# A change to a kernel

A Trainium2 kernel in raw Bass. Each change is traced through the code before it is run; then its result is given, and at the end why.

## The inputs

From the reference program:

~~~python
D_MODEL = 1024
BATCH = 1
SEQ = 512
DEPTH = 1
RET_HEADS = D_MODEL // 256
RET_QK_DIM = D_MODEL
RET_V_DIM = 2 * D_MODEL
RET_HEAD_QK = RET_QK_DIM // RET_HEADS
RET_HEAD_V = RET_V_DIM // RET_HEADS
RET_CHUNK = 128
ROPE_BASE = 10000.0
GN_EPS = 1e-5
CONV_DIM = D_MODEL
CONV_WIDTH = 31
LN_EPS = 1e-5
RMS_EPS = 1e-6
IN_SPLITS = (RET_QK_DIM, RET_QK_DIM, RET_V_DIM, RET_V_DIM, CONV_DIM, CONV_DIM, CONV_DIM, D_MODEL, D_MODEL)
IN_WIDTH = sum(IN_SPLITS)
MEM_LEN = 256
EPS = 1e-6
HEAD_DIM = 64
ATTN_WIDTH = D_MODEL // 2
ATTN_Q_HEADS = ATTN_WIDTH // HEAD_DIM
ATTN_KV_HEADS = 2
ATTN_REP = ATTN_Q_HEADS // ATTN_KV_HEADS
KV_WIDTH = ATTN_KV_HEADS * HEAD_DIM
WINDOW = 128
ATTN_BLOCK = 128
SGU_WIDTH = D_MODEL - ATTN_WIDTH
SGU_GROUP_DIM = 64
SGU_GROUPS = SGU_WIDTH // SGU_GROUP_DIM
SGU_CHUNK = 128
IN_WIDTH_2 = ATTN_WIDTH + 2 * KV_WIDTH + 2 * SGU_WIDTH
X_HEADS = 4
X_HEAD_DIM = D_MODEL // X_HEADS
N_GROUPS = 4
EXPERTS_PER_GROUP = 8
TOP_K = 2
MOE_BLOCK = 256
def setup_inputs(seed=0):
    out = dict(first_inputs(seed))
    for name, value in second_inputs(seed + 1).items():
        if name != "x":
            out[name + "_2"] = value
    return out
def setup_inputs(seed=0):
    import zlib
    import numpy as np
    out = dict(_drawn_inputs(seed))
    spreads = {}
    factors = {'conv_b': 4.25,
     'conv_ln_g': 4.19,
     'conv_ln_b': 8.0,
     'post_norm_g': 3.744,
     'q_norm_2': 2.953,
     'attn_sinks_2': 4.419,
     'sgu_norm_2': 4.14,
     'out_norm_sgu_2': 2.86,
     'norm_cross_2': 6.414,
     'norm_mem_2': 5.247,
     'cq_norm_2': 5.503,
     'ck_norm_2': 5.935,
     'norm_ffn_2': 8.0}
    for name, (base, spread) in spreads.items():
        noise = np.random.default_rng([zlib.crc32(name.encode()), seed]).standard_normal(out[name].shape)
        drawn = base * np.exp(spread * noise) if base else spread * noise
        out[name] = __import__('jax').numpy.asarray(drawn.astype(out[name].dtype))
    for name, factor in factors.items():
        out[name] = (out[name] * factor).astype(out[name].dtype)
    return out
~~~

## The kernel

This version passes the check below. Parts that the changes do not touch are left out, as marked.

~~~python
from contextlib import ExitStack
import concourse.bass as bass
import numpy as np
from concourse import mybir
P = 128
S = 512
D = 1024
MT = S // P
KT = D // P
HEADS, HQK, HV = 4, 256, 512
TAPS = 31
WIN_COLS = (1024, 1024, 2048, 2048, 1024, 1024, 1024, 1024, 1024)
# ... lines 13 to 15 left out
AH, AD = 8, 64
XH, XD = 4, 256
GROUPS, PER_GROUP = 4, 8
EXPERTS, FF = GROUPS * PER_GROUP, 512
SLOTS = 64
MAX_BLOCKS = EXPERTS + (2 * S - 1) // SLOTS + 1
RMS_EPS, GN_EPS, LN_EPS = 1e-6, 1e-5, 1e-5
NEG = -1e30
# ... lines 24 to 33 left out
def const_table():
# ... lines 35 to 38 left out
    first = np.where(np.arange(2 * P)[None, :] >= P, band, NEG)
    parts = [
# ... lines 41 to 67 left out
class Stage:
# ... lines 69 to 72 left out
    def place(self, k):
        return self.places[k]
    def before(self, k, i=0):
        b = self.places[k]
        return i * self.per[b] + (self.base[b] + self.places[:k].count(b))
def stages(n, plan):
    base, out = [0] * n, {}
    for name, uses, steps in plan:
        out[name] = st = Stage(base, uses)
        base = [b + steps * p for b, p in zip(base, st.per)]
    return out
class Chain:
    def __init__(self, eng, sem):
        self.eng, self.sem, self.base, self.count = eng, sem, 0, 0
# ... lines 87 to 89 left out
    def wait(self, but=0):
        self.eng.wait_ge(self.sem, self.base + (self.count - but))
# ... lines 92 to 103 left out
def head_banks(h):
    first, second = head_groups(h)
# ... lines 106 to 109 left out
BANK_PLAN = [
    ("hT", KT, 1), ("columns", 1, 1), ("mod", (1,), 1), ("conv", [CONV_BANKS[(k + 1) % 6] for k in range(5 * KT)], 1), ("hq0", GROUP_A, 1),
    *[stage for h in range(HEADS) for stage in head_banks(h)],
    *[(f"mix{n}", GROUP_A + GROUP_B, 1) for n in range(2)], ("mix2", GROUP_A, 1), ("gate", GROUP_B[2:], 1), ("mix2b", GROUP_B, 1),
# ... lines 114 to 119 left out
    ("h3T", [4 + t % 4 for t in range(KT)], 1), ("route", 8, 1), ("moe0", (0,), 1), ("moe_first", 4, 1),
    ("moe", 6, 1),
]
CHUNK_PLAN = [
    ("ada", 4, 1), ("conv", [(k + 1) % 3 for k in range(3 * KT)], 1), ("hq0", (1,), 1), *[(f"head{h}", (2, 0, 1), 1) for h in range(HEADS - 1)],
    (f"head{HEADS - 1}", (2, 0), 1),
# ... lines 126 to 132 stand in the diff
    first, chunk_of, ends = {}, [], {}
    def stage(name, per_chunk, last):
        first[name] = len(chunk_of)
# ... lines 136 to 138 left out
        ends.update({first[name] + p: fill for p, fill in last.items()})
# ... lines 140 to 149 left out
    used = [sum(1 for p in range(g % 4, g + 1, 4) if p not in ends) for g in range(len(chunk_of))]
    return first, chunk_of, ends, used
PIECE, PIECE_CHUNK, PIECE_FILLS, PIECE_USES = dense_pieces()
POOL_TAPS = 9
ROWS = TAPS + 3 + 5 + 3
FFN_COL = TAPS + 7
# ... lines 156 to 162 stand in the diff
            return ctx.enter_context(nc.sbuf_tensor(name, shape, dt))
        def sem(name):
            return ctx.enter_context(nc.semaphore(name))
        ring = sb("ring", [P, 3, 4096])
        const = sb("const", [P, CONSTS["freq"][1]])
        cols = sb("cols", [P, KT, ROWS])
# ... lines 169 to 177 stand in the diff
            lo, hi = CONSTS[name]
            return const[0:parts, lo:hi]
        ident = cst("ident")
        taken = [0]
        def carve(shape, at=None):
            n = int(np.prod(shape))
            lo = taken[0] if at is None else at
            assert lo + n <= ARENA, (lo, n)
            if at is None:
                taken[0] = lo + n
            v = arena[:, lo:lo + n]
            if len(shape) == 2:
                v = v.rearrange("p (a b) -> p a b", a=shape[0])
            if len(shape) == 3:
                v = v.rearrange("p (a b c) -> p a b c", a=shape[0], b=shape[1])
            return v
# ... lines 194 to 286 left out
        counts_over = carve([EXPERTS, S // SLOTS - 1])
        place_e = carve([MT, EXPERTS])
        e_tmp = carve([2 * MT, EXPERTS])
        slot_oh = carve([2 * MT, SLOTS])
# ... lines 291 to 293 left out
        h3T = carve([KT, S], at=expert_free)
        xg = carve([D])
        sg_h, t_h, hid = carve([FF]), carve([FF]), carve([FF])
# ... lines 297 to 302 stand in the diff
        assert taken[0] <= ARENA - MT * D
        top_i = sb("top_i", [P, MT, 8], U32)
        dest_i = sb("dest_i", [P, 3, 2 * MT], I32)
        slot_tok = sb("slot_tok", [SLOTS, 64], U32)
        idx = sb("idx", [SLOTS, 1], U32)
        idx_out = sb("idx_out", [SLOTS, 1], U32)
# ... lines 309 to 313 left out
        ps = ctx.enter_context(nc.psum_tensor("ps", [P, 8, 512], F32))
        bank_filled = [sem(f"bank{b}_filled") for b in range(8)]
        bank_drained = [sem(f"bank{b}_drained") for b in range(8)]
        weights_landed = [sem(f"weights{s}_landed") for s in range(3)]
        weights_used = [sem(f"weights{s}_used") for s in range(3)]
# ... lines 319 to 321 left out
        act_own, dve_own, dve_moe = (sem(n) for n in ("act_own", "dve_own", "dve_moe"))
# ... lines 323 to 354 left out
        y_low_ready, y_sum_ready = sem("y_low_ready"), sem("y_sum_ready")
        idx_ready, xg_in, xgT_hi, sg_h_ready, hid_ready, hidT_hi, y_added, y_blk_free = (sem(n) for n in (
# ... lines 357 to 365 stand in the diff
        block_w_ready, slot_w_ready, idx_out_ready = sem("block_w_ready"), sem("slot_w_ready"), sem("idx_out_ready")
        settled = sem("settled")
# ... lines 368 to 395 left out
        def piece_released(eng, g):
            if g in PIECE_FILLS:
                stage, k = PIECE_FILLS[g]
                eng.wait_ge(bank_filled[banks[stage].place(k)], banks[stage].before(k) + 1)
            else:
                eng.wait_ge(piece_used[g % 4], PIECE_USES[g])
        block = ctx.enter_context(nc.Block())
        @block.sync
        def _(sp):
            def chunk(stage, j, halves, i=0):
                st = chunks[stage]
                s, n = st.place(j), st.before(j, i)
                if not (isinstance(n, int) and n == 0):
                    sp.wait_ge(weights_used[s], n)
                for dst, src in halves(ring[:, s, :]):
                    sp.dma_start(dst, src).then_inc(weights_landed[s], 16)
# ... lines 412 to 419 left out
            sp.dma_start(c_col, a["c"][0].rearrange("(p t) -> p t", t=KT)).then_inc(c_in, 16)
# ... lines 421 to 441 left out
            for h in range(HEADS):
                chunk(f"head{h}", 0, lambda r: pair(r, w_in[:, :, OFF_V + h * HV:OFF_V + (h + 1) * HV]))
                chunk(f"head{h}", 1, lambda r: pair(r, w_in[:, :, OFF_Z + h * HV:OFF_Z + (h + 1) * HV]))
                if h:
                    sp.wait_ge(decay_used, h * MT)
                sp.dma_start(decay, a["decay"][h]).then_inc(decay_in, 16)
# ... lines 448 to 450 left out
            def mix_chunk(j):
                src = (w_ret[:, 0:KT], w_ret[:, KT:], w_conv)[j // 2]
                stage, use = ("mix", j) if j < 3 else ("mix_rest", j - 3)
                chunk(stage, use, lambda r: pair(r, src[:, :, j % 2 * 512:(j % 2 + 1) * 512]))
            def mix_gates(j):
                if j:
                    sp.wait_ge(gates_used, j)
                sp.dma_start(gates, gates_dram[j % 2 * 4:j % 2 * 4 + 4, :, j // 2, :].rearrange("t p n -> p t n")).then_inc(gates_in, 16)
            for j in range(3):
                mix_chunk(j)
            sp.wait_ge(gates_stored, (KT + 1) * 16)
            sp.wait_ge(retT_ready, HEADS * 4)
# ... lines 463 to 466 left out
            sp.wait_ge(actT_ready, 3 * KT)
            sp.dma_start(post_g, a["post_norm_g"].partition_broadcast(P)).then_inc(rows_in, 16)
            sp.dma_start(bada[0:1, :], a["b_ada"][:, 2 * D:]).then_inc(rows_in, 16)
# ... lines 470 to 481 left out
            sp.wait_ge(actT_ready, 5 * KT)
            for dst, v in ((qn_row, "q_norm_2"), (kn_row, "k_norm_2"), (sgun_row, "sgu_norm_2"), (sink_row, "attn_sinks_2")):
                sp.dma_start(dst, row(a[v]).partition_broadcast(P)).then_inc(gains_in, 16)
            sp.wait_ge(weights_used[2], chunks["moe"].before(2))
            sp.dma_start(sgu_w, a["sgu_w_2"].rearrange("g i j -> i g j")).then_inc(sguw_in, 16)
            project("out2", tiles(a["w_out_2"]))
            sp.wait_ge(actT_ready, 6 * KT)
            sp.dma_start(mem, a["mem_2"][0].rearrange("(m p) d -> p m d", p=P)).then_inc(mem_in, 16)
            for dst, v in ((cqn_row, "cq_norm_2"), (ckn_row, "ck_norm_2")):
                sp.dma_start(dst, row(a[v]).partition_broadcast(P)).then_inc(mem_in, 16)
            sp.dma_start(ffn_row, row(a["norm_ffn_2"]).partition_broadcast(P)).then_inc(ffn_in, 16)
            sp.dma_start(wr[:, :, 0:GROUPS], tiles(a["w_router_group_2"])).then_inc(ffn_in, 16)
            for g in range(GROUPS):
                lo = 8 + g * PER_GROUP
                sp.dma_start(wr[:, :, lo:lo + PER_GROUP], tiles(a["w_router_expert_2"][g])).then_inc(ffn_in, 16)
# ... lines 497 to 528 stand in the diff
        @block.tensor
        def _(pe):
            def landed(stage, j, i=0):
                st = chunks[stage]
                pe.wait_ge(weights_landed[st.place(j)], (st.before(j, i) + 1) * 32)
                return ring[:, st.place(j), :]
            def bank(stage, k, i=0):
                st = banks[stage]
                n = st.before(k, i)
                if not (isinstance(n, int) and n == 0):
                    pe.wait_ge(bank_drained[st.place(k)], n)
                return ps[:, st.place(k), :]
            def filled(stage, k, last):
                last.then_inc(bank_filled[banks[stage].place(k)], 1)
            def product(o, lhs, rhs):
                for k, (l, r) in enumerate(zip(lhs, rhs)):
                    mm = pe.matmul(o, l, r, start=(k == 0), stop=(k == len(lhs) - 1))
                return mm
            def turn(stage, k, pieces, n=P, i=0):
                o = bank(stage, k, i)
                pe.nop().then_inc(settled, 1)
                for q, piece in enumerate(pieces):
                    rows = piece.shape[0]
                    f = int(np.prod(piece.shape[1:]))
                    mm = pe.transpose(o[0:f, q * n:q * n + rows], piece, ident[0:rows, 0:rows])
                filled(stage, k, mm)
            def project(stage, srcT, mtiles, widths, rows_wait=None):
                k = 0
                for j, n in enumerate(widths):
                    r = landed(stage, j)
                    w = r[:, 0:KT * n].rearrange("p (k n) -> p k n", k=KT)
                    for m in range(mtiles):
                        o = bank(stage, k)
                        mm = product(o[:, 0:n], [srcT[:, t, m * P:(m + 1) * P] for t in range(KT)],
                                     [w[:, t, :] for t in range(KT)])
                        mm.then_inc(bank_filled[banks[stage].place(k)], 1)
                        k += 1
            def split_product(o, lhs, rhs, start, stop):
                pe.matmul(o, lhs[1], rhs[0], start=start, stop=False)
                pe.matmul(o, lhs[0], rhs[1], start=False, stop=False)
                return pe.matmul(o, lhs[0], rhs[0], start=False, stop=stop)
            def hi_lo(v):
                return [v[:, h] for h in range(2)]
# ... lines 572 to 577 left out
            def split_project(stage, widths, g, first_bank=0, ready=None):
                k = first_bank
                for n in widths:
                    ks = 1024 // n
                    for q in range(KT // ks):
                        w = split(g).rearrange("p h (k n) -> p h k n", k=ks)
                        for m in range(MT):
                            o = bank(stage, k + m) if q == 0 else ps[:, banks[stage].place(k + m), :]
                            for c in range(ks):
# ... lines 587 to 589 left out
                                mm = split_product(o[:, 0:n], hi_lo(actT[:, :, t, m * P:(m + 1) * P]),
# ... lines 591 to 607 left out
            for g in range(4):
                pe.wait_ge(ada_ready, g + 1)
                for c in range(4):
                    mm = product(o[:, 4 * g + c:4 * g + c + 1], [ada_sum[:, 2 * g + q, c * P:(c + 1) * P] for q in range(2)],
# ... lines 612 to 617 left out
            first = [(bank("conv", n), conv_weights(n)) for n in range(2)]
            for t in range(KT):
                pe.wait_ge(actT_ready, t + 1)
                for n, (o, w) in enumerate(first):
                    mm = conv_step(o, w, t)
# ... lines 623 to 718 left out
            for gp in range(4):
                o = bank("sgu", gp).rearrange("p (a c d) -> p a c d", a=2, c=MT)
                for c in range(2):
                    g = 2 * gp + c
                    mm = pe.matmul(o[:, c], sgu_wT[:, g, :], g_tok[:, :, g * AD:(g + 1) * AD], start=True, stop=True)
                filled("sgu", gp, mm)
            for n in range(MT):
# ... lines 726 to 732 left out
                for hd in range(AH):
# ... lines 734 to 736 left out
                    for w in halves:
                        mm = pe.matmul(o[:, hd * AD:(hd + 1) * AD], pT[:, 2 * hd + w, :],
# ... lines 739 to 761 left out
            for m in range(MT):
                for hp in range(2):
                    o = bank("xs", 2 * m + hp).rearrange("p (a k) -> p a k", a=2)
                    for c in range(2):
                        hd = 2 * hp + c
                        mm = product(o[:, c, :], [xqT[:, 2 * hd + q, m * P:(m + 1) * P] for q in range(2)],
# ... lines 768 to 779 left out
            def logits(t):
                pe.wait_ge(h3T_ready if t % 2 else h3T_even, t // 2 + 1)
                for m in range(MT):
                    o = ps[:, banks["route"].place(m), :] if t else bank("route", m)
                    mm = pe.matmul(o[:, 0:LOGITS], h3T[:, t, m * P:(m + 1) * P], wr[:, t, :], start=(t == 0), stop=(t == KT - 1))
# ... lines 785 to 796 left out
            mm = product(o[:, MT * EXPERTS:(MT + 1) * EXPERTS], [cst("ones")], [oh_before[:, MT, :]])
            filled("route", 4, mm)
            o = bank("route", 6)[0:SLOTS, 0:64]
            for q in range(2 * MT):
                if q % MT == 0:
                    pe.wait_ge(slot_oh_ready, q // MT + 1)
                mm = pe.matmul(o, slot_oh[:, q, :], block_oh[:, q, :], start=q == 0, stop=q == 2 * MT - 1)
            filled("route", 6, mm)
            pe.wait_ge(plan_col_ready, 1)
            filled("route", 5, pe.transpose(bank("route", 5)[0:1, 0:P], plan_col, ident))
            def turn_slots(stage, k, rows, n, i=0):
                o = bank(stage, k, i)
                pe.nop().then_inc(settled, 1)
                for q in range(n):
                    mm = pe.transpose(o[:, q * SLOTS:(q + 1) * SLOTS], rows[0:SLOTS, :].rearrange("s (p t) -> s t p", t=n)[:, q, :],
                                      ident[0:SLOTS, 0:SLOTS])
                filled(stage, k, mm)
            pe.wait_ge(plan_ready, 2)
            steps = pe.snap(pe.value_load(n_steps[0:1, 0:1], min_val=EXPERTS - 1, max_val=MAX_BLOCKS - 1))
            pe.wait_ge(xg_in, 16)
            turn_slots("moe0", 0, xg, KT)
# ... lines 818 to 835 stand in the diff
                st = banks["moe"]
                ys = [bank("moe", 4 + g, c) for g in range(2)]
# ... lines 838 to 854 stand in the diff
                                       [block_w[:, q, :] for q in range(2 * MT)]))
            turn_hidden("moe_first", 0)
            with pe.Fori(0, steps) as r:
                up("moe", r + 1, r)
                down(r)
                turn_hidden("moe", r + 1, r)
            down(steps)
        @block.scalar
        def _(act):
            own = Chain(act, act_own)
            def full(stage, k, i=0):
                st = banks[stage]
                act.wait_ge(bank_filled[st.place(k)], st.before(k, i) + 1)
                return ps[:, st.place(k), :]
            def drained(stage, k, ins):
                ins.then_inc(bank_drained[banks[stage].place(k)], 1)
            def release(stage, j):
                act.nop().then_inc(weights_used[chunks[stage].place(j)], 1)
            split_to = [0]
            def ahead(upto):
                for g in range(split_to[0], upto):
                    stage, j, k, _ = PIECE_CHUNK[g]
                    st = chunks[stage]
                    if k == 0:
                        act.wait_ge(weights_landed[st.place(j)], (st.before(j) + 1) * 32)
                    if g >= 4:
                        piece_released(act, g - 4)
                    act.copy(parts[:, g % 4, 0, :], ring[:, st.place(j), k * 1024:(k + 1) * 1024]).then_inc(dense_hi, 1)
                split_to[0] = max(upto, split_to[0])
            sets = [0]
            def roots(src, dst, eps_col, scale=1.0):
                sets[0] += 1
                act.wait_ge(ms_ready, sets[0])
                act.activation(dst, src, ACT.Sqrt, bias=eps[:, eps_col:eps_col + 1], scale=scale).then_inc(rms_ready, 1)
# ... lines 889 to 892 left out
            for v in per_feature:
                act.dma_start(colrows[at:at + v.shape[0], :], v).then_inc(cols_in, 16)
# ... lines 895 to 1062 left out
            for k in range(16):
# ... lines 1064 to 1066 left out
                dst, n = ((q_tok, 512), (kv_tok, 256), (u_tok, 512), (g_tok, 512))[j]
# ... lines 1068 to 1076 left out
            for n in range(MT):
                act.wait_ge(smax_ready, n + 1)
                half = 16 * (n % 2)
# ... lines 1080 to 1130 left out
            for k in range(8):
                take("xpT", k, xpT[:, k, :], done=xpT_ready)
# ... lines 1133 to 1139 left out
            for t in range(1, KT, 2):
                own(act.activation(h3T[:, t, :], full("h3T", t), ACT.Copy, scale=cols[:, t, FFN_COL:FFN_COL + 1]))
                own.wait()
# ... lines 1143 to 1158 stand in the diff
            act.wait_ge(gate_in, 2)
            act.activation(dl, dl, ACT.Exp).then_inc(gate_ready, 1)
            act.wait_ge(plan_ready, 2)
            steps = act.snap(act.value_load(n_steps[0:1, 0:1], min_val=EXPERTS - 1, max_val=MAX_BLOCKS - 1))
            def high_hidden(stage, i=0):
# ... lines 1164 to 1204 stand in the diff
            own = Chain(dve, dve_own)
            def full(stage, k, i=0):
                st = banks[stage]
                dve.wait_ge(bank_filled[st.place(k)], st.before(k, i) + 1)
                return ps[:, st.place(k), :]
            def drained(stage, k, ins):
                ins.then_inc(bank_drained[banks[stage].place(k)], 1)
            def mean_squares(srcs, dst, junk, ready_n=None):
                for m, s in enumerate(srcs):
                    own(dve.tensor_tensor_reduce(out=junk, in0=s, in1=s, scale=1.0, scalar=0.0, op0=ALU.mult,
                                                 op1=ALU.add, accum_out=dst[:, m:m + 1]))
# ... lines 1216 to 1273 left out
            def weigh_rows(stage, j, dst):
                st = chunks[stage]
# ... lines 1276 to 1488 left out
                        own(dve.tensor_tensor(gate_post[:, g * 512:(g + 1) * 512], full("gate", g),
                                              post_g[:, g * 512:(g + 1) * 512], ALU.mult))
# ... lines 1491 to 1713 left out
                own(dve.scalar_tensor_tensor(out=lg[:, m, :], in0=full("route", m)[:, 0:LOGITS], scalar=st_r[:, m:m + 1],
                                             in1=no_group, op0=ALU.mult, op1=ALU.add))
# ... lines 1716 to 1782 left out
            drained("route", 4, dve.nop())
# ... lines 1784 to 1812 left out
            own(dve.tensor_scalar(slot_tok[:, :], full("route", 6)[0:SLOTS, 0:64], float(SKIPPED),
                                  cst("last_row")[0:SLOTS, :], ALU.add, ALU.min))
            own.wait()
            drained("route", 6, dve.nop())
            dve.nop().then_inc(slots_ready, 1)
            own(dve.tensor_copy(plan_row[:, :], full("route", 5)[0:1, 0:P]))
            own.wait()
            drained("route", 5, dve.nop())
# ... lines 1821 to 1830 stand in the diff
            own.wait()
            own(dve.tensor_tensor(tden, tden, gsum, ALU.mult))
# ... lines 1833 to 1838 left out
            own.wait()
            dve.nop().then_inc(block_w_ready, 1)
# ... lines 1841 to 1849 stand in the diff
                drained(stage, 3, dve.tensor_tensor(hidT[:, :, 1, :], o, hidT[:, :, 0, :].bitcast(F32), ALU.subtract))
            def add_rows(c):
                dve.wait_ge(y_blk_free, c + 1)
                dve.wait_ge(y_low_ready, (c + 1) * 2)
                for g in range(2):
                    moe(dve.tensor_tensor(y_blk[0:SLOTS, g * 512:(g + 1) * 512], full("moe", 4 + g, c)[0:SLOTS, :],
                                          y_low[0:SLOTS, g * 512:(g + 1) * 512], ALU.add))
                moe.wait()
                for g in range(2):
                    drained("moe", 4 + g, dve.nop())
# ... lines 1860 to 1906 stand in the diff
            moe.count = 0
# ... lines 1908 to 1914 stand in the diff
            own = Chain(pool, pool_own)
            split_to = [0]
            def lows(upto):
                for g in range(split_to[0], upto):
                    stage, j, k, last = PIECE_CHUNK[g]
                    st = chunks[stage]
                    pool.wait_ge(dense_hi, g + 1)
                    pool.tensor_tensor(parts[:, g % 4, 1, :], ring[:, st.place(j), k * 1024:(k + 1) * 1024],
                                       parts[:, g % 4, 0, :].bitcast(F32), ALU.subtract).then_inc(dense_split, 1)
                    if last:
                        pool.wait_ge(dense_split, g + 1)
                        pool.nop().then_inc(weights_used[st.place(j)], 1)
# ... lines 1927 to 1939 left out
            for i in range(KT):
                lows(5 * i + 7)
                taps(i, 2, 5)
                lows(5 * i + 8)
# ... lines 1944 to 1954 stand in the diff
            pool.wait_ge(slots_ready, 1)
            def gather(b):
                pool.tensor_copy(idx[:, :], slot_tok[:, bass.ds(b, 1)]).then_inc(idx_ready, 1)
                pool.wait_ge(idx_ready, b + 1)
                pool.nop().then_inc(settled, 1)
                pool.indirect_dma_start(xg[0:SLOTS, :], None, h3_rows, bass.IndirectOffsetOnAxis(ap=idx[:, 0:1], axis=0),
                                        bounds_check=S - 1, oob_is_err=False).then_inc(xg_in, 16)
            def add_to_out(c):
                pool.wait_ge(y_sum_ready, c + 1)
                pool.tensor_copy(idx_out[:, :], slot_tok[:, bass.ds(c, 1)]).then_inc(idx_out_ready, 1)
                pool.wait_ge(idx_out_ready, c + 1)
                pool.nop().then_inc(settled, 1)
                pool.indirect_dma_start(out[0], bass.IndirectOffsetOnAxis(ap=idx_out[:, 0:1], axis=0), y_blk[0:SLOTS, :], None,
                                        bounds_check=S - 1, oob_is_err=False, compute_op=ALU.add).then_inc(y_added, 16)
# ... lines 1969 to 1971 left out
            def turned(stage, i=0):
                st = banks[stage]
                pool.wait_ge(bank_filled[st.place(0)], st.before(0, i))
# ... lines 1975 to 1994 stand in the diff
            add_to_out(steps)
_INS = ["x", "c", "positions", "w_ada", "b_ada", "pre_norm_g", "w_in", "conv_w", "conv_b", "conv_ln_g", "conv_ln_b",
# ... lines 1997 to 2012 left out
~~~

## The check

Each version is built for the chip and then run in the instruction-level simulator with its race detector on. The run must end, and the outputs must be finite and agree with the reference within bounds. A version can fail by a data race, a semaphore race, a deadlock, NaN or inf, wrong values, a read of memory that it has not written, or a refusal by the build. The simulator fills memory that was never written with NaN and refuses most reads of bytes that still belong to an earlier tile.

## Change 1, to the kernel above

~~~diff
--- before.py
+++ after.py
@@ -126,7 +126,6 @@
     ("mix", (1, 2, 0), 1), ("gate", (1, 2), 1), ("mix_rest", (0, 1, 2), 1), ("out", 2, 1), ("in2", (2, 0, 1, 0), 1),
     ("out2", 2, 1), ("xk", 2, 1), ("xv", 2, 1), ("xq", 2, 1), ("xout", 2, 1), ("moe", 3, 1),
 ]
-MOE_PIECES = [("moe_first", 8, 1), ("moe", 12, 1)]
 def mix_use(n, k):
     return ("mix2b", k - 4) if n == 2 and k >= 4 else (f"mix{n}", k)
 def dense_pieces():
@@ -156,7 +155,7 @@
 LOGITS = 8 + EXPERTS
 BLOCK2_COLS = 5
 def build(nc, a, out):
-    banks, chunks, pieces = stages(8, BANK_PLAN), stages(3, CHUNK_PLAN), stages(4, MOE_PIECES)
+    banks, chunks = stages(8, BANK_PLAN), stages(3, CHUNK_PLAN)
     ctx = ExitStack()
     with ctx:
         def sb(name, shape, dt=F32):
@@ -169,9 +168,13 @@
         sgub = sb("sgub", [P, 8])
         act_parts = sb("act_parts", [P, 2 * KT * S], F32R)
         actT = act_parts[:, :].rearrange("p (h t n) -> p h t n", h=2, t=KT)
-        xgT = act_parts[:, 0:2 * KT * SLOTS].rearrange("p (h t n) -> p h t n", h=2, t=KT)
+        xgT = act_parts[:, 0:2 * KT * SLOTS].rearrange("p (t h n) -> p t h n", h=2, t=KT)
         hidT = act_parts[:, 2 * KT * SLOTS:2 * (KT + 4) * SLOTS].rearrange("p (t h n) -> p t h n", h=2, t=4)
         parts = sb("parts", [P, 4, 2, 1024], F32R)
+        more_parts = act_parts[:, 2048:8192].rearrange("p (s h n) -> p s h n", s=3, h=2)
+        def piece_parts(n):
+            s = (n - 4) % 7
+            return parts[:, s] if s < 4 else more_parts[:, s - 4]
         small = sb("small", [P, 512])
         arena = sb("arena", [P, ARENA])
         def cst(name, parts=P):
@@ -297,6 +300,8 @@
         y_blk = carve([D])
         taken[0] = expert_free + KT * S
         y_low = carve([D])
+        xg_whole = carve([KT, 2, SLOTS])
+        twice = carve([SLOTS])
         block_w = block_oh
         slot_w = carve([64])
         assert taken[0] <= MT * D + 10 * D + 2 * XD + D
@@ -357,9 +362,10 @@
             "idx_ready", "xg_in", "xgT_hi_ready", "sg_h_ready", "hid_ready", "hidT_hi_ready", "y_added", "y_blk_free"))
         half_landed = [sem(f"expert_half{n}_landed") for n in range(6)]
         piece_hi = sem("piece_hi_ready")
-        piece_split = [sem(f"piece{n}_split") for n in range(12)]
+        piece_split = {n: sem(f"piece{n}_split") for n in range(4, 12)}
+        w1_half_used = sem("w1_half_used")
         piece_used = [sem(f"parts{n}_used") for n in range(4)]
-        moe_used = [sem(f"moe_parts{n}_used") for n in range(3)]
+        up_used, down_used = sem("up_pieces_used"), sem("down_pieces_used")
         dense_split = sem("dense_pieces_split")
         pool_own, actT_hi, h3T_ready = sem("pool_own"), sem("actT_hi_ready"), sem("h3T_ready")
         conv_stored, conv_back = sem("conv_stored"), sem("conv_back")
@@ -497,32 +503,50 @@
             for stage, w in (("xk", "w_ck_2"), ("xv", "w_cv_2"), ("xq", "w_cq_2"), ("xout", "w_co_2")):
                 project(stage, tiles(a[w]))
             experts_w = [a[n].rearrange("e (p t) f -> e p (t f)", p=P) for n in ("w1_2", "w3_2", "w2_2")]
-            def expert_weights(j, expert, before=None):
+            def expert_half(j, n, expert):
                 src = experts_w[j][bass.ds(expert, 1)].rearrange("o p n -> p (o n)")
+                sp.dma_start(ring[:, j, n * 2048:(n + 1) * 2048],
+                             src[:, n * 2048:(n + 1) * 2048]).then_inc(half_landed[2 * j + n], 16)
+            def split_half(j, n, expert, blocks):
+                for c in range(2):
+                    sp.wait_ge(piece_split[4 * j + 2 * n + c], blocks)
+                sp.nop().then_inc(settled, 1)
+                expert_half(j, n, expert)
+            def w1_first(expert, blocks):
+                sp.wait_ge(w1_half_used, blocks)
+                sp.nop().then_inc(settled, 1)
+                expert_half(0, 0, expert)
+            def w1_second(expert, stage, i=0):
+                st = banks[stage]
+                sp.wait_ge(bank_filled[st.place(1)], st.before(1, i) + 1)
+                sp.nop().then_inc(settled, 1)
+                expert_half(0, 1, expert)
+            for j in (1, 0, 2):
+                sp.wait_ge(weights_used[j], chunks["moe"].before(j))
                 for n in range(2):
-                    dst, half = ring[:, j, n * 2048:(n + 1) * 2048], src[:, n * 2048:(n + 1) * 2048]
-                    for c in range(2):
-                        if before is not None:
-                            sp.wait_ge(piece_split[4 * j + 2 * n + c], before)
-                    sp.dma_start(dst, half).then_inc(half_landed[2 * j + n], 16)
-            for j in (2, 0, 1):
-                sp.wait_ge(weights_used[j], chunks["moe"].before(j))
-                expert_weights(j, 0)
+                    expert_half(j, n, 0)
             sp.wait_ge(row_ready, 3 * MT)
             sp.dma_start(h3_rows.rearrange("(m p) d -> p m d", p=P), h3_tok).then_inc(h3_stored, 16)
             sp.dma_start(out_v, x).then_inc(out_done, 16)
-            for j in range(2):
-                expert_weights(j, 1, 1)
+            w1_first(1, 1)
+            for n in range(2):
+                split_half(1, n, 1, 1)
+            w1_second(1, "moe_first")
             sp.wait_ge(plan_ready, 2)
             steps = sp.snap(sp.value_load(n_steps[0:1, 0:1], min_val=EXPERTS - 1, max_val=MAX_BLOCKS - 1))
             def planned(b):
                 return sp.snap(sp.value_load(plan_row[0:1, bass.ds(b, 1)], min_val=0, max_val=EXPERTS - 1))
             with sp.Fori(0, sp.snap(steps - 1)) as r:
                 e, e_before = planned(r + 2), planned(r + 1)
-                for j in range(2):
-                    expert_weights(j, e, r + 2)
-                expert_weights(2, e_before, r + 1)
-            expert_weights(2, planned(steps), steps)
+                w1_first(e, r + 2)
+                for n in range(2):
+                    split_half(1, n, e, r + 2)
+                w1_second(e, "moe", r)
+                for n in range(2):
+                    split_half(2, n, e_before, r + 1)
+            e = planned(steps)
+            for n in range(2):
+                split_half(2, n, e, steps)
             sp.wait_ge(out_done, 16)
             sp.wait_ge(y_added, steps * 16 + 16)
             sp.nop().then_inc(settled, 1)
@@ -818,18 +842,28 @@
             def up(stage, b, i=0):
                 st = banks[stage]
                 pe.wait_ge(bank_drained[st.place(0)], st.before(0, i))
-                for j in range(2):
-                    o = bank(stage, 1 + j, i)[0:SLOTS, :]
-                    for n in range(4):
-                        pe.wait_ge(piece_split[4 * j + n], b + 1)
-                        for c in range(2):
-                            t = 2 * n + c
-                            mm = split_product(o, hi_lo(xgT[:, :, t, :]), hi_lo(parts[:, n, :, c * 512:(c + 1) * 512]),
-                                               t == 0, t == KT - 1)
-                        if n == 3:
-                            filled(stage, 1 + j, mm)
-                        else:
-                            mm.then_inc(moe_used[n], 1)
+                o = bank(stage, 1, i)
+                for t in range(KT):
+                    if t % 4 == 0:
+                        pe.wait_ge(half_landed[t // 4], (b + 1) * 16)
+                    mm = pe.matmul(o, xg_whole[:, t].rearrange("p h s -> p (h s)"), ring[:, 0, t * 512:(t + 1) * 512],
+                                   start=t == 0, stop=t == KT - 1)
+                    if t == 3:
+                        mm.then_inc(w1_half_used, 1)
+                filled(stage, 1, mm)
+                o = bank(stage, 2, i)
+                for n in range(4, 8):
+                    pe.wait_ge(piece_split[n], b + 1)
+                    w = piece_parts(n)
+                    for c in range(2):
+                        t = 2 * (n - 4) + c
+                        rows = xgT[:, t].rearrange("p h s -> p (h s)")
+                        pe.matmul(o, rows, w[:, 0, c * 512:(c + 1) * 512], start=t == 0, stop=False)
+                        mm = pe.matmul(o, rows, w[:, 1, c * 512:(c + 1) * 512], start=False, stop=t == KT - 1)
+                    if n == 7:
+                        filled(stage, 2, mm)
+                    else:
+                        mm.then_inc(up_used, 1)
                 pe.wait_ge(xg_in, (b + 2) * 16)
                 turn_slots(stage, 0, xg, KT, i)
             def down(c):
@@ -838,17 +872,23 @@
                 pe.wait_ge(bank_drained[st.place(3)], st.before(3, c))
                 for n in range(4):
                     pe.wait_ge(piece_split[8 + n], c + 1)
+                    w = piece_parts(8 + n)
                     for g in range(2):
                         rows = hidT[:, n].rearrange("p h s -> p (h s)")
-                        pe.matmul(ys[g], rows, parts[:, n, 0, g * 512:(g + 1) * 512], start=n == 0, stop=False)
-                        mm = pe.matmul(ys[g], rows, parts[:, n, 1, g * 512:(g + 1) * 512], start=False, stop=n == 3)
+                        pe.matmul(ys[g], rows, w[:, 0, g * 512:(g + 1) * 512], start=n == 0, stop=False)
+                        mm = pe.matmul(ys[g], rows, w[:, 1, g * 512:(g + 1) * 512], start=False, stop=n == 3)
                         if n == 3:
                             filled("moe", 4 + g, mm)
                     if n < 3:
-                        mm.then_inc(moe_used[n], 1)
+                        mm.then_inc(down_used, 1)
             def turn_hidden(stage, b, i=0):
                 pe.wait_ge(hid_ready, b + 1)
-                turn_slots(stage, 3, hid, 4, i)
+                o = bank(stage, 3, i)
+                pe.nop().then_inc(settled, 1)
+                for q in range(4):
+                    mm = pe.matmul(o[:, q * SLOTS:(q + 1) * SLOTS], hid.rearrange("s (p t) -> s t p", t=4)[:, q, :],
+                                   twice, start=True, stop=True)
+                filled(stage, 3, mm)
             up("moe_first", 0)
             pe.wait_ge(block_w_ready, 1)
             filled("route", 7, product(bank("route", 7)[0:SLOTS, 0:64], [slot_oh[:, q, :] for q in range(2 * MT)],
@@ -1143,16 +1183,15 @@
                 drained("h3T", t, act.nop())
                 act.nop().then_inc(h3T_ready, 1)
             def high(n, block, used=None, ends=None):
-                j = n // 4
-                act.wait_ge(half_landed[2 * j + n % 4 // 2], (block + 1) * 16)
+                act.wait_ge(half_landed[2 * (n // 4) + n % 4 // 2], (block + 1) * 16)
                 if ends is not None:
                     full(*ends)
                 elif used is not None:
-                    act.wait_ge(moe_used[n % 4], used)
-                act.copy(parts[:, n % 4, 0, :], ring[:, j, n % 4 * 1024:(n % 4 + 1) * 1024]).then_inc(piece_hi, 1)
+                    act.wait_ge(down_used if n in (8, 9, 10) else up_used, used)
+                act.copy(piece_parts(n)[:, 0, :], ring[:, n // 4, n % 4 * 1024:(n % 4 + 1) * 1024]).then_inc(piece_hi, 1)
             for g in range(len(PIECE_CHUNK) - 4, len(PIECE_CHUNK)):
                 piece_released(act, g)
-            for n in range(4):
+            for n in range(4, 8):
                 high(n, 0)
             act.wait_ge(gate_in, 1)
             act.activation(gexp, gexp, ACT.Exp).then_inc(gate_ready, 1)
@@ -1164,41 +1203,48 @@
                 o = full(stage, 3, i)
                 act.copy(hidT[:, :, 0, :], o[:, 0:4 * SLOTS].rearrange("p (t n) -> p t n", t=4)).then_inc(hidT_hi, 1)
             def high_rows(stage, k, i=0):
-                act.copy(xgT[:, 0].rearrange("p t n -> p (t n)"), full(stage, k, i)).then_inc(xgT_hi, 1)
-            def up(stage, b, first, i=0, ends=None):
-                for n in range(first, first + 3):
-                    high(n, b, used=pieces[stage].before(n, i))
-                high(first + 3, b, ends=ends)
-                if first == 4:
-                    act.activation(sg_h[0:SLOTS, :], full(stage, 1, i)[0:SLOTS, :], ACT.Sigmoid).then_inc(sg_h_ready, 1)
+                o = full(stage, k, i).rearrange("p (t n) -> p t n", t=KT)
+                act.copy(xg_whole, o.unsqueeze(2).to_broadcast([P, KT, 2, SLOTS])).then_inc(xgT_hi, 1)
+                act.copy(xgT[:, :, 0, :], o).then_inc(xgT_hi, 1)
+            def gate(stage, i=0):
+                act.activation(sg_h, full(stage, 1, i), ACT.Sigmoid).then_inc(sg_h_ready, 1)
             def low_rows(c):
                 for g in range(2):
                     act.copy(y_low[0:SLOTS, g * 512:(g + 1) * 512],
                              full("moe", 4 + g, c)[SLOTS:2 * SLOTS, :]).then_inc(y_low_ready, 1)
-            def down(c):
-                for n in range(3):
-                    high(8 + n, c, used=pieces["moe"].before(8 + n, c))
-                high(11, c, ends=("moe", 2, c))
             high_rows("moe0", 0)
-            up("moe_first", 0, 4, ends=("moe_first", 1))
+            gate("moe_first")
             high_rows("moe_first", 0)
-            up("moe", 1, 0, ends=("moe_first", 2))
+            for h in range(2):
+                own(act.copy(slot_w[h * SLOTS:(h + 1) * SLOTS, :], full("route", 7)[0:SLOTS, 0:64]))
+            own.wait()
+            drained("route", 7, act.nop())
+            act.nop().then_inc(slot_w_ready, 1)
+            for n in (4, 5, 6):
+                high(n, 1, used=n - 3)
+            high(7, 1, ends=("moe_first", 2))
             high_hidden("moe_first")
-            up("moe", 1, 4, ends=("moe", 1))
-            down(0)
+            for n in (8, 9, 10):
+                high(n, 0)
+            gate("moe")
+            high(11, 0, used=4)
             high_rows("moe", 0)
             with act.Fori(0, act.snap(steps - 1)) as r:
-                up("moe", r + 2, 0, r + 1, ends=("moe", 5, r))
+                high(4, r + 2, ends=("moe", 5, r))
+                for n in (5, 6):
+                    high(n, r + 2, used=r * 3 + n)
+                high(7, r + 2, ends=("moe", 2, r))
                 low_rows(r)
                 high_hidden("moe", r)
-                up("moe", r + 2, 4, r + 1, ends=("moe", 1, r + 1))
-                down(r + 1)
+                for n in (8, 9, 10):
+                    high(n, r + 1, used=r * 3 + (n - 7))
+                gate("moe", r + 1)
+                high(11, r + 1, used=r * 3 + 7)
                 high_rows("moe", 0, r + 1)
             low_rows(act.snap(steps - 1))
             high_hidden("moe", act.snap(steps - 1))
-            for n in range(3):
-                high(8 + n, steps, used=pieces["moe"].before(n, steps))
-            high(11, steps, ends=("moe", 5, act.snap(steps - 1)))
+            for n in range(8, 12):
+                high(n, steps, ends=("moe", 5, act.snap(steps - 1)))
             low_rows(steps)
         @block.vector
         def _(dve):
@@ -1821,10 +1867,8 @@
             dve.nop().then_inc(plan_ready, 1)
             def low(n, done):
                 dve.wait_ge(piece_hi, done + 1)
-                dve.tensor_tensor(parts[:, n % 4, 1, :], ring[:, n // 4, n % 4 * 1024:(n % 4 + 1) * 1024],
-                                  parts[:, n % 4, 0, :].bitcast(F32), ALU.subtract).then_inc(piece_split[n], 1)
-            for n in range(3):
-                low(n, n)
+                dve.tensor_tensor(piece_parts(n)[:, 1, :], ring[:, n // 4, n % 4 * 1024:(n % 4 + 1) * 1024],
+                                  piece_parts(n)[:, 0, :].bitcast(F32), ALU.subtract).then_inc(piece_split[n], 1)
             dve.wait_ge(gate_ready, 2)
             own(dve.tensor_reduce(gsum, gexp.rearrange("p (m g) -> p m g", g=GROUPS), AX.X, ALU.add))
             own(dve.tensor_scalar(tden, dl, 1.0, None, ALU.add))
@@ -1841,9 +1885,8 @@
             steps = dve.snap(dve.value_load(n_steps[0:1, 0:1], min_val=EXPERTS - 1, max_val=MAX_BLOCKS - 1))
             moe = Chain(dve, dve_moe)
             def rest(stage, k, dst, i=0):
-                n = dst.shape[2] * dst.shape[3]
-                d = [dst[:, h].rearrange("p t n -> p (t n)") for h in range(2)]
-                drained(stage, k, dve.tensor_tensor(d[1], full(stage, k, i)[:, 0:n], d[0].bitcast(F32), ALU.subtract))
+                o = full(stage, k, i).rearrange("p (t n) -> p t n", t=KT)
+                drained(stage, k, dve.tensor_tensor(dst[:, :, 1, :], o, dst[:, :, 0, :].bitcast(F32), ALU.subtract))
             def low_hidden(stage, c, i=0):
                 dve.wait_ge(hidT_hi, c + 1)
                 o = full(stage, 3, i)[:, 0:4 * SLOTS].rearrange("p (t n) -> p t n", t=4)
@@ -1860,47 +1903,44 @@
                 dve.nop().then_inc(y_sum_ready, 1)
             def gate(stage, b, i=0):
                 dve.wait_ge(sg_h_ready, b + 1)
-                moe(dve.tensor_tensor(t_h[0:SLOTS, :], full(stage, 1, i)[0:SLOTS, :], sg_h[0:SLOTS, :], ALU.mult))
+                moe(dve.tensor_tensor(t_h, full(stage, 1, i), sg_h, ALU.mult))
                 moe.wait()
                 drained(stage, 1, dve.nop())
             def hidden(stage, b, i=0):
-                w = slot_w[0:SLOTS, b:b + 1] if isinstance(b, int) else slot_w[0:SLOTS, bass.ds(b, 1)]
-                moe(dve.scalar_tensor_tensor(out=hid[0:SLOTS, :], in0=full(stage, 2, i)[0:SLOTS, :], scalar=w,
-                                             in1=t_h[0:SLOTS, :], op0=ALU.mult, op1=ALU.mult))
+                w = slot_w[:, b:b + 1] if isinstance(b, int) else slot_w[:, bass.ds(b, 1)]
+                moe(dve.scalar_tensor_tensor(out=hid, in0=full(stage, 2, i), scalar=w, in1=t_h, op0=ALU.mult, op1=ALU.mult))
                 moe.wait()
                 drained(stage, 2, dve.nop())
                 dve.nop().then_inc(hid_ready, 1)
-                dve.wait_ge(xgT_hi, b + 2)
+                dve.wait_ge(xgT_hi, b * 2 + 4)
                 rest(stage, 0, xgT, i)
-            dve.wait_ge(xgT_hi, 1)
+            dve.wait_ge(xgT_hi, 2)
             rest("moe0", 0, xgT)
-            for n in (4, 5, 6):
+            for n in (4, 5, 6, 7):
+                low(n, n - 4)
+            own(dve.tensor_tensor(twice, ident[:, 0:SLOTS], ident[:, SLOTS:2 * SLOTS], ALU.add))
+            gate("moe_first", 0)
+            dve.wait_ge(slot_w_ready, 1)
+            hidden("moe_first", 0)
+            for n in (4, 5, 6, 7):
                 low(n, n)
-            gate("moe_first", 0)
-            own(dve.tensor_copy(slot_w[0:SLOTS, :], full("route", 7)[0:SLOTS, 0:64]))
-            own.wait()
-            drained("route", 7, dve.nop())
-            hidden("moe_first", 0)
-            for n in (0, 1, 2):
-                low(n, 8 + n)
             low_hidden("moe_first", 0)
-            for n in (4, 5, 6):
-                low(n, 8 + n)
+            for n in (8, 9, 10):
+                low(n, n)
             gate("moe", 1)
-            for n in (8, 9, 10):
-                low(n, 8 + n)
+            low(11, 11)
             hidden("moe", 1)
             with dve.Fori(0, dve.snap(steps - 1)) as r:
                 moe.enter(r, 4)
-                for n in (0, 1, 2):
-                    low(n, r * 12 + (20 + n))
+                for n in (4, 5, 6, 7):
+                    low(n, r * 8 + (8 + n))
                 low_hidden("moe", r + 1, r)
+                low(8, r * 8 + 16)
                 add_rows(r)
-                for n in (4, 5, 6):
-                    low(n, r * 12 + (20 + n))
+                for n in (9, 10):
+                    low(n, r * 8 + (8 + n))
                 gate("moe", r + 2, r + 1)
-                for n in (8, 9, 10):
-                    low(n, r * 12 + (20 + n))
+                low(11, r * 8 + 19)
                 hidden("moe", r + 2, r + 1)
             assert moe.at == moe.per, (moe.at, moe.per)
             moe.base = steps * moe.per
@@ -1908,7 +1948,7 @@
             low_hidden("moe", steps, dve.snap(steps - 1))
             add_rows(dve.snap(steps - 1))
             for n in (8, 9, 10, 11):
-                low(n, steps * 12 + n)
+                low(n, steps * 8 + (n - 4))
             add_rows(steps)
         @block.gpsimd
         def _(pool):
@@ -1944,11 +1984,6 @@
                 taps(i, 5, POOL_TAPS)
                 lows(5 * i + 9)
             lows(len(PIECE_CHUNK))
-            def low(n, done):
-                pool.wait_ge(piece_hi, done + 1)
-                pool.tensor_tensor(parts[:, n % 4, 1, :], ring[:, n // 4, n % 4 * 1024:(n % 4 + 1) * 1024],
-                                   parts[:, n % 4, 0, :].bitcast(F32), ALU.subtract).then_inc(piece_split[n], 1)
-            low(3, 3)
             pool.wait_ge(h3_stored, 16)
             pool.wait_ge(plan_ready, 1)
             steps = pool.snap(pool.value_load(n_steps[0:1, 0:1], min_val=EXPERTS - 1, max_val=MAX_BLOCKS - 1))
@@ -1975,20 +2010,14 @@
             gather(0)
             turned("moe_first")
             gather(1)
-            low(7, 7)
             turned("moe", 0)
             gather(2)
-            for n in (3, 7, 11):
-                low(n, 8 + n)
             pool.wait_ge(out_done, 16)
             pool.nop().then_inc(y_blk_free, 1)
             with pool.Fori(0, pool.snap(steps - 1)) as r:
+                add_to_out(r)
                 turned("moe", r + 1)
                 gather(r + 3)
-                low(3, r * 12 + 23)
-                add_to_out(r)
-                for n in (7, 11):
-                    low(n, r * 12 + (20 + n))
                 added(r)
             add_to_out(pool.snap(steps - 1))
             added(pool.snap(steps - 1))
~~~

### Trace

1. Hunks in order.
- `MOE_PIECES` and `pieces` go.
- `xgT` is laid out `t h n`; `more_parts` is `act_parts[:, 2048:8192]`; `piece_parts(n)` picks a slot.
- The arena gains `xg_whole` (1024) and `twice` (64), before `slot_w`.
- Semaphores: `piece_split` keeps 4..11; `w1_half_used`, `up_used`, `down_used` are added; `moe_used` goes.
- SP: w1 halves are released by PE, w3/w2 halves by splits.
- PE: w1 is a whole fp32 product from `ring`; w3 is a 128-row product; `turn_hidden` multiplies by `twice`.
- ACT: new piece order, two copies of rows, `slot_w` in both halves.
- DVE: does all lows, plus `twice`; gate and hidden cover 128 rows.
- Pool: loses its lows; `add_to_out(r)` moves ahead of the gather.

2. Space and aliases. `more_parts` holds 3*2*1024 = 6144 = 8192-2048. `xgT` ends at 1024 and `hidT` at 1536, so they do not meet it. Slots: n=4..7 take parts 0..3, n=8,9,10 take more 0..2, and n=11 gives 7%7 = 0, which is parts[0], shared with n=4. The arena grows by 1088 floats per partition under two asserts; `expert_free` and ARENA are in left-out lines, so that sum cannot be formed. The earlier owners of those bytes are also unseen.

3. Does piece 11 overwrite piece 4 too early? PE order is up(0), turn_hidden(0), then up(r+1), down(r), turn_hidden(r+1). `up_used` rises by 3 a block (n=4,5,6). `high(11, 0, used=4)` needs block 1's n=4 read. In the loop, `r*3 + 7` at r=0 is 7 = two blocks plus n=4 of block 2. Piece 4 of block r+2 waits for `("moe", 5, r)`, the last matmul of down(r), which read piece 11. The slot alternates correctly, at r=steps-2 too.

4. Other reuse. n=5,6 wait for `r*3 + n`: 5 and 6 at r=0, block 1's reads. n=7 waits for bank 2 at moe i=r, block r+1. n=8,9,10 for block 1 wait for `down_used` 1,2,3. The final `high(n, steps, ends=("moe", 5, steps-1))` covers all four. Each increment sits on the second matmul, so the low half is read as well.

5. `piece_hi` counts. ACT emits 4..7 (1-4), 4..7 (5-8), 8,9,10 (9-11), 11 (12), then eight a trip. DVE waits: n-4+1 gives 1..4; n+1 gives 5..8; 9..11; `low(11, 11)` 12. Loop r=0: n=4 waits 13, n=8 waits 17, n=9 18, n=10 19, n=11 20. After steps-1 trips the total is 8*steps+4; `steps * 8 + (n - 4)` plus 1 gives 8*steps+5 at n=8. All agree.

6. Ring halves. PE waits for `half_landed[t // 4]`, index 0 or 1, at (b+1)*16. Is w1 refilled while being read? The first half covers t=0..3, and `w1_half_used` is on t=3. The second waits for bank 1 filled, on t=7. MATMULs complete in order, so both close. w3 and w2 halves wait for both splits, and each split waited for its high copy. No two DMAs on one half semaphore are in flight together, since each release follows a wait for the prior landing.

7. Rows. `high_rows` copies to `xg_whole` with a step-0 h dimension: partition plus three free dimensions, ACT reading PSUM, writing SBUF. Both copies increment `xgT_hi`. DVE waits for 2, then `b * 2 + 4`: 4 at b=0, 6 at b=1. `rest` then drains bank 0, and PE waits for that drain before up, so `xg_whole`, high and low are all ready. Overwriting waits for bank 0 filled, issued after up's matmuls on PE. ACT and DVE do not read bank 0 together.

8. Arithmetic. Bank 1 holds the full w1 product in rows 0-63 and again in 64-127. Bank 2 holds xhi*w3 above and xlo*w3 below. `hid` is their product with `t_h` and `slot_w`, linear in bank 2. `twice[k, s]` is one at k=s and k=s+64, so the matmul gives hid[s]+hid[s+64], transposed. Four `start=True` matmuls in bank 3 use disjoint columns and none accumulates later; the Trainium skill's PSUM page says the flag clears bits, not data. Operands are plain fp32 on both sides; the w3 product has F32R on both.

9. `slot_w`. ACT copies bank 7 rows 0:64 to both halves, `own.wait()`, then `slot_w_ready`; DVE waits for 1 before `hidden`. Both halves of `sg_h`, `t_h` and `hid` are written full height before reading. No NaN source appears.

10. `twice` is written with `own(...)` and no `own.wait()`. Does PE see it? PE waits for `hid_ready`, whose nop follows `moe.wait()` on the later `hid` instruction. The Trainium skill calls VectorE's queue strict FIFO, and the held completion belongs to an instruction two DVE arithmetic operations later. A completion count of the later operation thus covers the earlier one, unless the detector demands `dve_own` itself. This is the thinnest link.

11. Deadlock, prologue. SP's `w1_first(1, 1)` needs up(0), which needs `h3_stored` issued earlier, gather(0) and block 0's halves. PE route 7 needs `block_w_ready`, whose DVE code precedes `rest("moe0")`. ACT reaches route 7 after `high_rows("moe_first")`, served by gather(1). DVE hidden(0) then needs `slot_w_ready` and `xgT_hi` 4, both available. ACT's `gate("moe")` waits for up(1)'s w1, whose bank 1 was drained by gate 0. Everything advances.

12. Deadlock, loop r=0. ACT high(4,2) needs down(0), which has piece 11 of block 0 and bank 3 drained. w3 for block 2 is issued after splits 4..7 reach 2. w2 for block 1 waits for bank 1 of up(1). DVE `low(8, 16)` precedes `add_rows(0)`, but ACT's `low_rows(0)` and `high_hidden` precede high 8. Pool `add_to_out(0)` waits for that sum, then gather(3) feeds up(2), whose piece work comes before its xg wait. No cycle. At r=steps-2 block `steps` gets w1 and w3; its w2 follows from `planned(steps)`.

13. Banks and shared rows. Sigmoid reads bank 1 before DVE, by `sg_h_ready`. `y_low` is rewritten only after bank 4 refills, which needs `add_rows`' drain. `idx_out` is rewritten after `added(r)`. DVE's moe count per trip stays 2+1+1 = 4.

14. Weighing. No fault was found in the printed lines. What remains is the unseen arena sum and aliases (H or B) and the `twice` ordering (B). The riskiest new access is piece 11 sharing parts[0] with piece 4, closed by `used=r * 3 + 7` and `ends=("moe", 5, r)`. The forecast is a pass.

Verdict before the run: it passes the check (chance of passing: 80 in 100).

### Result

The version passed the check. It also gave the right result on a Trainium2 chip.

## Why change 1 passed

A near version failed with a data race:

~~~text
PsumBankConflict: PSUM bank conflict (core 0): Activation READ(ps) and the earlier DVE READ(ps) both use PSUM bank 7, partitions 0-31, and nothing orders them: the earlier instruction is DVE instruction #990 and engine Activation is only synchronized with DVE instructions through #987.
Prior Instruction I-10297 : DVE TensorCopy wait:S[bank7_filled]>=38 out=[dt.float32@arena_set+13416:[[21740, 64], [1, 64]]] in=[dt.float32@ps_set+3584:[[4096, 64], [1, 64]]]  update:S[dve_own]++1
Current Instruction I-7572 : ACT TensorCopy wait:S[bank7_filled]>=38 out=[dt.float32@arena_set+1404776:[[21740, 64], [1, 64]]] in=[dt.float32@ps_set+3584:[[4096, 64], [1, 64]]]  update:S[slot_w_ready]++1
~~~

From that version to this one:

~~~diff
--- before.py
+++ after.py
@@ -1216,5 +1216,9 @@
             gate("moe_first")
             high_rows("moe_first", 0)
-            act.copy(slot_w[SLOTS:2 * SLOTS, :], full("route", 7)[0:SLOTS, 0:64]).then_inc(slot_w_ready, 1)
+            for h in range(2):
+                own(act.copy(slot_w[h * SLOTS:(h + 1) * SLOTS, :], full("route", 7)[0:SLOTS, 0:64]))
+            own.wait()
+            drained("route", 7, act.nop())
+            act.nop().then_inc(slot_w_ready, 1)
             for n in (4, 5, 6):
                 high(n, 1, used=n - 3)
@@ -1917,8 +1921,5 @@
             own(dve.tensor_tensor(twice, ident[:, 0:SLOTS], ident[:, SLOTS:2 * SLOTS], ALU.add))
             gate("moe_first", 0)
-            own(dve.tensor_copy(slot_w[0:SLOTS, :], full("route", 7)[0:SLOTS, 0:64]))
-            own.wait()
             dve.wait_ge(slot_w_ready, 1)
-            drained("route", 7, dve.nop())
             hidden("moe_first", 0)
             for n in (4, 5, 6, 7):
~~~

A place that a near version broke is PSUM bank 7, where `full("route", 7)` must reach both halves of `slot_w`. In this version only ScalarE reads that fill: `for h in range(2)` runs two `act.copy` instructions in ACT's queue. `own.wait()` holds until both have completed, before `drained("route", 7, act.nop())` frees the bank and `slot_w_ready` lets DVE run `hidden("moe_first", 0)`.

The near version split the work: ACT copied the upper half and DVE copied `slot_w[0:SLOTS, :]`. Both instructions in the message wait for the same `bank7_filled>=38`, so one fill released both. DVE's `dve.wait_ge(slot_w_ready, 1)` came after its copy and did not order the two reads. The message names DVE #990, with ACT synchronized only through #987, in partitions 0-31.

The rule comes from the message and from the Trainium skill's PSUM page: two engines may not access one bank and 32-partition quadrant at once, read against read included. By that page colliding reads mostly return wrong data and the run ends with status 1004; the near version on a chip was not run. In the kernel before the change DVE alone read this fill of the bank, so no second reader of it could collide.

The trace in hindsight. The forecast was right. Step 9 comes closest: it follows the ACT copies, `own.wait()` and `slot_w_ready`, but asks only whether the data arrives, not whether a second engine reads bank 7. Step 13 checks bank sharing only for bank 1. The recounts hold: `piece_hi` 12 before the loop and 8*steps+4 after it, `up_used` 7 at r=0, `xgT_hi` 4 then 6, and four DVE chain operations a trip. The run settles step 10's doubt about `twice` for the checker, and step 2's open arena total as far as this build and run go. Step 2 rested on left-out lines for that total and the earlier owners of the bytes.

To carry over. When a change makes a second engine need the contents of a PSUM bank, check that one engine does all the reads or that a semaphore orders the two readers; waiting for the same fill does not order them.
